# A change to a kernel

A Trainium2 kernel in raw Bass. Each change is traced through the code before it is run; then its result is given, and at the end why.

## The inputs

From the reference program:

~~~python
D_MODEL = 1024
BATCH = 1
SEQ = 512
DEPTH = 2
GRID_W = 64
CTX_LEN = 256
N_MIXERS = 2
N_FNET_LAYERS = (DEPTH + 1) // 2
N_RWKV_LAYERS = DEPTH // 2
N_VRES_LAYERS = N_RWKV_LAYERS - 1
FNET_GROUPS = 4
FNET_GROUP_DIM = D_MODEL // FNET_GROUPS
HEAD_SIZE = 64
N_HEADS = D_MODEL // HEAD_SIZE
D_DECAY_LORA = 64
D_AAA_LORA = 64
D_MV_LORA = 32
D_GATE_LORA = 128
N_DIRS = 2
N_EXPERTS = 16
D_EXPERT = 1024
CAPACITY_FACTOR = 2
NORM_EPS = 1e-6
LNX_EPS = 64e-5
HEAD_DIM = 64
N_GROUP_HEADS = 4
GROUP_WIDTH = N_GROUP_HEADS * HEAD_DIM
MIX_WIDTH = 4 * GROUP_WIDTH
MLA_Q_RANK = 256
MLA_KV_RANK = 128
MLA_NOPE = 64
MLA_ROPE = 32
MLA_V = 64
SWA_KV_HEADS = 2
SWA_WINDOW = 128
IDX_HEADS = 8
IDX_DIM = 32
DSA_TOPK = 256
FOX_HEADS = 4
D_FF = 4 * D_MODEL
ROPE_THETA = 10000.0
Q_BLOCK = 128
EPS = 1e-6
IN_WIDTH = sum(IN_SPLITS)
_drawn_inputs = setup_inputs
def setup_inputs(seed=0):
    out = dict(first_inputs(seed))
    for name, value in second_inputs(seed + 1).items():
        if name != "x":
            out[name + "_2"] = value
    return out
def setup_inputs(seed=0):
    import zlib
    import numpy as np
    out = dict(_drawn_inputs(seed))
    spreads = {}
    factors = {'ada_b': 3.033,
     'fnet_bo': 7.535,
     'rw_w1': 3.38,
     'rw_w2': 3.361,
     'rw_lnx_b': 8.0,
     'mla_q_norm_2': 8.0,
     'mla_kv_norm_2': 5.794,
     'swa_sinks_2': 8.0,
     'fox_b_f_2': 3.88}
    for name, (base, spread) in spreads.items():
        noise = np.random.default_rng([zlib.crc32(name.encode()), seed]).standard_normal(out[name].shape)
        drawn = base * np.exp(spread * noise) if base else spread * noise
        out[name] = __import__('jax').numpy.asarray(drawn.astype(out[name].dtype))
    for name, factor in factors.items():
        out[name] = (out[name] * factor).astype(out[name].dtype)
    return out
~~~

## The kernel

This version passes the check below. Parts that the changes do not touch are left out, as marked.

~~~python
import concourse.bass as bass
from concourse import mybir
from contextlib import ExitStack, contextmanager
import itertools
import math
import numpy as np
D = 1024
KT = D // 128
NX, NC = 512, 256
NE = 16
CAPX, CAPC = 2 * NX // NE, 2 * NC // NE
FILL = CAPX + CAPC
HALF = 512
RING = 3
ADA_SLABS, FNET_SLABS, EXPERT_SLABS, RWKV_SLABS, LAYER_SLABS = 12, 3, 6, 9, 24
# ... lines 16 to 20 left out
HEADS = 4
# ... lines 22 to 26 left out
_n = 0
# ... lines 28 to 33 left out
_n = 0
# ... lines 35 to 42 left out
_n = 0
# ... lines 44 to 48 left out
FN = {}
_n = 0
for _name, _w in [("C", 2 * 129), ("S", 2 * 128), ("cx", 2 * 257), ("cc", 129), ("sx", 2 * 255), ("sc", 127), ("alt", 386), ("w128", 1024)]:
    FN[_name] = (_n, _n + _w)
# ... lines 53 to 60 left out
RK_PE, RK_DVE, RK_ACT, RK_POOL = [], [], [], []
LV_DVE, LV_ACT, LV_POOL = [], [], []
# ... lines 63 to 94 left out
    _k, _rest = _name[0], _name[1:]
# ... lines 96 to 106 left out
    elif _k in ("bc", "y"):
# ... lines 108 to 113 left out
        _d, _l, _g = _rest
# ... lines 115 to 135 left out
AT_PE, AT_DVE, AT_ACT = [], [], []
# ... lines 137 to 166 left out
    _k = _name[0]
# ... lines 168 to 178 left out
class Steps:
    def __init__(self, order):
        self.order, self.last = order, 0
    def next(self, *name):
        at = place_in(self.order, name)
        n, self.last = at - self.last, at
        assert n > 0, name
        return n
    def one(self, *name):
        n = self.next(*name)
        assert n == 1, name
        return n
    def rest(self):
        n, self.last = len(self.order) - self.last, 0
        return n
# ... lines 194 to 197 left out
    def at(self, more=0):
        v = self.n + more
        for i, per in self.loops:
            v = i * per + v
        return v
# ... lines 203 to 207 left out
EX_DVE = {
    True: ["hid0", "putc", "hid1", "ys0", "ys1",
           "sx0", "sx1", "sx2", "sx3", "sc0", "sx4", "sx5", "sx6", "sx7", "sc1"],
# ... lines 211 to 218 stand in the diff
    True: {
# ... lines 220 to 238 left out
def place_in(order, name):
    return order.index(name) + 1
# ... lines 241 to 244 left out
        self.bank, self.width = 0, 8
        self.doubled = False
        self.first = False
    def add(self, name):
        self.t[name].n += 1
        return 1
    def next(self, name):
        self.t[name].n += 1
        return self.t[name].at()
    def first_bank(self):
        self.bank = 0
        return self.t["filled"].at()
# ... lines 257 to 260 left out
    def next_bank(self):
        self.bank += 1
        return self.K.banks[(self.bank - 1) % self.width]
# ... lines 264 to 266 left out
    def slot(self):
        name = self.source()
        return self.t[name].n % RING + (RING if name == "more" else 0)
    def landed(self):
        turn = self.t[self.source()]
        v = 16 * (turn.n // RING + 1)
        for i, per in turn.loops:
            v = i * (16 * per // RING) + v
        return v
    def next_slab(self):
        at = self.slot()
        self.t[self.source()].n += 1
        return (self.K.first_ring if self.first else self.K.ring)[at]
    @contextmanager
    def loop(self, name, turns):
        first = {k: t.n for k, t in self.t.items()}
        with self.eng.Fori(0, turns) as i:
            for k, t in self.t.items():
                t.loops.append((i, PER.get(name, {}).get(k, 0)))
            yield i
            for k, t in self.t.items():
                t.loops.pop()
                got = t.n - first[k]
                if got and got != PER.get(name, {}).get(k, 0):
                    self.K.wrong.add((name, k, got))
                if got:
                    t.n = first[k] + PER.get(name, {}).get(k, 0) * turns
def build(nc, slabs_d, vecs_d, tabs1_d, tabs2_d, aux_d, lora_d, x_d, ctx_d, out_d, kv_d):
# ... lines 295 to 299 left out
    with stack:
        def sb(name, shape):
            return stack.enter_context(nc.sbuf_tensor(name, shape, f32))
        def sem(name):
            return stack.enter_context(nc.semaphore(name))
        ring = [sb(f"ring{s}", [128, KT, HALF]) for s in range(RING)]
        resx, resc = sb("resx", [128, KT, NX]), sb("resc", [128, KT, NC])
        hx, hc = sb("hx", [128, KT, NX]), sb("hc", [128, KT, NC])
        vecs, tabs1 = sb("vecs_sb", [128, NVEC]), sb("tabs1_sb", [128, NTAB1])
        mod = sb("mod", [128, 2, 6, KT, 2])
        mods = mod[:, :, :, :, :].rearrange("p l j k c -> p (l j k) c")
        cell = sb("cell", [1, 1])[:, :]
        tiny = sb("tiny", [128, 1])[:, :]
        work = sb("work", [128, WORK])
        PB = stack.enter_context(nc.psum_tensor("bank", [128, 8, 512], f32))
        P = [PB[:, i, :] for i in range(8)]
        slab_loaded = [sem(f"slab_loaded{s}") for s in range(2 * RING)]
# ... lines 317 to 320 left out
        norm_dve, norm_act, norm_pe, norm_pool = (sem(n) for n in ("norm_dve", "norm_act", "norm_pe", "norm_pool"))
        final_squared, gain_squared, final_added, final_summed = (sem(n) for n in ("final_squared", "gain_squared", "final_added", "final_summed"))
        squares_added, early_added = sem("squares_added"), sem("early_added")
        late_summed, late_copied, late_turned, late_placed, late_ready = (sem(n) for n in ("late_summed", "late_copied", "late_turned", "late_placed", "late_ready"))
        mix_filled, mix_drained = sem("mix_filled"), sem("mix_drained")
        ff_pe, ff_act, ff_drained, ff_made, ff_pool, ff_turned = (sem(n) for n in ("ff_pe", "ff_act", "ff_drained", "ff_made", "ff_pool", "ff_turned"))
# ... lines 327 to 332 stand in the diff
        asked, answered, tables_loaded, aux_loaded, stored = (sem(n) for n in ("asked", "answered", "tables_loaded", "aux_loaded", "stored"))
# ... lines 334 to 336 left out
        def vec(name):
            return vecs[:, VEC[name][0]:VEC[name][1]]
# ... lines 339 to 348 left out
        def flat(t):
            return t[:, :, :].rearrange("p a b -> p (a b)")
        ident, ones, headones = tab("ident"), tab("ones"), tab("headones")
# ... lines 352 to 354 left out
        norm_g = vec("norm_g").rearrange("p (l j k) -> p l j k", l=2, j=2)
        mixes = vec("mix").rearrange("p (j k) -> p j k", j=6)
        rwp = vec("rwp").rearrange("p (q j) -> p q j", q=KT + 1)
        router = vec("router").rearrange("p (l k e) -> p l k e", l=2, k=KT)
        layer2 = vec("layer2").rearrange("p (l j) -> p l j", l=2)
        segx = (resx, hx, NX, 0)
        segc = (resc, hc, NC, 1)
        sqx, sqc = cut(work, 0, KT, NX), cut(work, KT * NX, KT, NC)
        rstd = cut(work, KT * (NX + NC), NX + NC)
# ... lines 364 to 370 stand in the diff
        AO, o = cut(work, o, 3, 4 * 128), o + 12 * 128
# ... lines 372 to 375 left out
        w128, o = cut(work, o, D), o + D
        assert o <= 16384
        ux, uc = cut(work, 16384, KT, NX), cut(work, 16384 + KT * NX, KT, NC)
        wsum = [cut(work, 16384 + 4096 * q, 8, HALF) for q in range(2)]
        o = 16384 + 8192
        nyq, o = cut(work, o, KT, 2), o + 2 * KT
        ghalf, o = cut(work, o, KT, 2), o + 2 * KT
        ngate, o = cut(work, o, KT, 2), o + 2 * KT
# ... lines 384 to 393 left out
        slot, o = cut(work, o, 768), o + 768
# ... lines 395 to 406 left out
        index = stack.enter_context(nc.sbuf_tensor("index", [128, 2], mybir.dt.uint32))
# ... lines 408 to 413 left out
        best, best_place = slot[0:48, 0:CAPX], slot[0:48, CAPX:2 * CAPX]
        places_x, gates_x, places_c, gates_c = (slot[:, 2 * CAPX + NE // 2 * q:2 * CAPX + NE // 2 * (q + 1)] for q in range(4))
        before = KT * (NX + NC) + NX + NC
        wide_router, before = cut(work, before, 2, KT, 32), before + 2 * KT * 32
        logit_shift, before = cut(work, before, 6, NE), before + 6 * NE
        less_shift, before = work[0:NE, before:before + 2], before + 2
        token_root, before = cut(work, before, 6), before + 6
# ... lines 421 to 432 left out
        used = o
# ... lines 434 to 523 left out
        S, o = cut(work, o, HEADS, NX), o + HEADS * NX
# ... lines 525 to 561 left out
        spread, o = cut(tabs1, o, 256), o + 256
# ... lines 563 to 572 left out
        lows, sums, esink = ([cut(hcf, o + at + HEADS * j, HEADS) for j in range(2)] for at in (0, 8, 16))
# ... lines 574 to 598 left out
        def ex_count(order, l, i, name, first=0):
# ... lines 600 to 608 left out
        def ex_bank(l, name):
            return P[EX_BANK[l == 0][name][0]]
# ... lines 611 to 616 stand in the diff
        def wide(what, half):
            if what == "r":
# ... lines 619 to 622 left out
        def rk_done(engine, p, *name):
            order = {"pe": RK_PE, "dve": RK_DVE, "act": RK_ACT, "pool": RK_POOL}[engine]
            return {"pe": rk_pe, "dve": rk_dve, "act": rk_act, "pool": rk_pool}[engine], rk_count(order, p, name)
        def lv_done(engine, p, *name):
            order = {"lvd": LV_DVE, "lva": LV_ACT, "lvp": LV_POOL}[engine]
# ... lines 628 to 648 left out
        lv_dve, lv_act, lv_pool = (sem(n) for n in ("lv_dve", "lv_act", "lv_pool"))
        block = stack.enter_context(nc.Block())
        @block.sync
# ... lines 652 to 659 stand in the diff
                at = n % (2 * RING)
                sp.dma_start(K.ring[at].rearrange("p a b -> p (a b)") if at >= RING else flat(ring[at]), slabs_d[first]).then_inc(slab_loaded[at], 16)
            def load_first(n, first):
                at = (n - ADA_SLABS - FNET_SLABS) % (2 * RING)
                sp.dma_start(K.first_ring[at].rearrange("p a b -> p (a b)") if at > RING else flat(K.first_ring[at]), slabs_d[first]).then_inc(slab_loaded[at], 16)
            def single(first, last, apart):
                for n in range(first, last):
                    sp.wait_ge(slab_used, n + 1 - apart)
                    load(n + RING)
            def experts(l, first, apart):
                others = {1: ("act", "g0"), 3: ("dve", "hid0"), 5: ("act", "g1"), 7: ("dve", "hid1"), 10: ("dve", "ys0"), 11: ("dve", "ys1")}
                def pair(i, last=False):
                    by_pe = 0
                    for q in range(12):
                        if q in others:
                            engine, step = others[q]
# ... lines 676 to 688 left out
            for n in range(RING):
                load(n)
            e0 = ADA_SLABS + FNET_SLABS + LATE_SLABS
            m0 = e0 + NE * EXPERT_SLABS
# ... lines 693 to 703 stand in the diff
            sp.wait_ge(*rt_done("dve", "rows"))
            sp.dma_start(token_places, tabs1_d[:, TAB1["places"][0]:TAB1["places"][1]]).then_inc(places_loaded, 16)
            for n in range(f0, e0):
                sp.wait_ge(slab_used, n + 1)
# ... lines 708 to 750 left out
        def _(pe):
            me = Side(pe, K)
            t = me.t
            def mm(out, lhsT, rhs, k, n):
                return pe.matmul(out, lhsT, rhs, start=(k == 0), stop=(k == n - 1))
            def square_sum(k, parts):
                pe.wait_ge(norm_act, me.next("na"))
                for sq, b, n in parts:
                    m = mm(b[:, 0:n], ones, sq[:, k, 0:n], k, KT)
                if k == KT - 1:
                    m.then_inc(norm_pe, me.add("np"))
# ... lines 762 to 772 left out
            def kept_warm(b, n, width=512):
                for _ in range(n):
                    pe.matmul(b[:, 0:width], ident, tabs1[:, 0:width], start=True, stop=True)
# ... lines 776 to 786 left out
            def dense(segs, first=None, again=None):
# ... lines 788 to 799 left out
                pe.drain().then_inc(slab_used, 1)
            def dense_summed(segs, parts, n):
                for half in range(2):
                    dense(segs, again=(norm_dve, me.t["nd"].at(1)))
# ... lines 804 to 820 stand in the diff
                bank, q = (P[4], n) if n < 4 else (P[5], n - 4) if n < 6 else (P[2], n - 6) if n < 10 else (P[4], n - 10)
                for k in range(KT):
                    for g in range(4):
                        m = mm(bank[32 * g:32 * g + 32, 128 * q:128 * q + 128], cs[:, k, :], w[:, k, 128 * g:128 * g + 128], k, KT)
                if n in (3, 5, 9, 11):
                    m.then_inc(late_summed, 1)
                pe.drain().then_inc(slab_used, 1)
            def late_rows_turned(part):
                b, first, count = late_parts[part]
# ... lines 830 to 859 stand in the diff
                        pe.wait_ge(drained, me.reused())
                    b = me.next_bank()
                    name, wide_ = ("S", 128) if part is AO else ("C", 129)
                    for q in range(2):
                        for k in range(2):
# ... lines 865 to 867 left out
                            if i == 4:
# ... lines 869 to 875 stand in the diff
                mm(b[0:n, 0:257], of(AN)[0:2, :], fn("alt")[0:2, 0:257], 0, 3)
# ... lines 877 to 880 left out
            for g in range(4):
                for part in range(2):
# ... lines 883 to 887 left out
                    else:
                        mm(b[:, 0:255], AO[:, 0, 128 * g:128 * g + 128], fn("sx", 0, 255), 0, 2)
                        mm(b[:, 0:255], AO[0:127, 1, 128 * g:128 * g + 128], fn("sx", 1, 255)[0:127, :], 1, 2)
# ... lines 891 to 901 stand in the diff
            def raw_logits(tiles):
                pe.wait_ge(norm_dve, me.t["nd"].at(max(tiles) + 1))
                for h, b, n, j in ((resx, P[4], NX, 0), (resc, P[5], NC, 1)):
                    for k in tiles:
# ... lines 906 to 912 stand in the diff
                    for j in range(2):
                        m = mm(P[5][:, 16 + NE * j:16 + NE * j + NE], less_shift[:, j:j + 1].to_broadcast([NE, 128]), ident[0:NE, 0:NE], 0, 1)
                    m.then_inc(rt_pe, rt.one("spread"))
                if f == 6:
# ... lines 917 to 923 stand in the diff
                    b = me.next_bank()
                    n = 386 if part == 0 else 382
# ... lines 926 to 932 stand in the diff
            added_squares(1, [(sqx, P[6], NX), (sqc, P[7], NC)])
            raw_logits(range(4, KT)).then_inc(rt_pe, rt.one("raw"))
# ... lines 935 to 937 left out
            def first_routing():
# ... lines 939 to 976 left out
                def spread(b, at, rows, count, table, places):
# ... lines 978 to 982 left out
                spread(P[7], 0, of_x, CAPX, best_place, x_places)
                spread(P[7], 32, of_c, CAPC, best_place, c_places).then_inc(rt_pe, rt.one("index"))
                spread(P[6], 8, of_x, CAPX, best, x_places)
# ... lines 986 to 992 stand in the diff
                else:
# ... lines 994 to 1726 left out
        def _(act):
            me = Side(act, K)
            t = me.t
            def tile_square(k, segs, wait=True):
                if wait:
                    act.wait_ge(norm_dve, me.next("nd"))
                for res, sq in segs:
                    m = act.activation(sq[:, k, :], res[:, k, :], ACT.Square)
                m.then_inc(norm_act, me.add("na"))
            def tile_squares(segs, wait=True):
                for k in range(KT):
                    tile_square(k, segs, wait)
            def root(root, parts):
                act.wait_ge(norm_pe, me.next("np"))
                at = 0
                for b, n in parts:
                    act.activation(root[:, at:at + n], b[:, 0:n], ACT.Ln, bias=tiny, scale=1.0 / D)
                    at += n
                act.drain()
                act.activation(root[:, 0:at], root[:, 0:at], ACT.Exp, scale=-0.5).then_inc(norm_act, me.add("na"))
            def shifts(segs, l, which):
                for k in range(KT):
                    act.wait_ge(norm_dve, me.next("nd"))
                    for h, j in segs:
# ... lines 1751 to 1773 stand in the diff
                act.wait_ge(late_summed, summed)
                act.activation(late[first // LATE_SLABS][:, first % LATE_SLABS:first % LATE_SLABS + n, :].rearrange("p a b -> p (a b)"), bank[:, 0:128 * n], ACT.Copy).then_inc(late_copied, 1)
            def first_routing():
                rt = Steps(RT_ACT)
# ... lines 1778 to 2172 left out
        def _(v):
            me = Side(v, K)
            t = me.t
            def pass_on():
                v.memset(cell, 0.0)
            def tt(out, a, b, op):
                v.tensor_tensor(out, a, b, op)
            def ts(out, a, s1, op0, s2=None, op1=None):
                if op1 is None:
                    v.tensor_scalar(out, a, s1, None, op0)
                else:
                    v.tensor_scalar(out, a, s1, s2, op0, op1)
            def stt(out, a, s, b, op0, op1):
                v.scalar_tensor_tensor(out, a, s, b, op0, op1)
            def bc(x, *shape):
                return x.to_broadcast(list(shape))
# ... lines 2189 to 2191 left out
            def scaled(segs, root, gain):
                for k in range(KT):
# ... lines 2194 to 2197 left out
                    m.then_inc(norm_dve, me.add("nd"))
            def modulated(l, which):
                return lambda k, j: mod[:, l, 3 * which + 1, k, j:j + 1]
# ... lines 2201 to 2235 stand in the diff
            tt(nyq, nyq, mod[:, 0, 0, :, :], ALU.add)
# ... lines 2237 to 2249 stand in the diff
                    b = me.next_bank()
                    w = 256 if part is AO else 258
# ... lines 2252 to 2257 stand in the diff
                    v.wait_ge(filled, me.next("filled"))
                    b = me.next_bank()
                    v.tensor_copy(dst[:, g, :], b[:, 0:n]).then_inc(drained, 1)
            v.wait_ge(filled, me.next("filled"))
            v.tensor_copy(FM[0:4, :], me.next_bank()[0:4, 0:386]).then_inc(drained, 1)
# ... lines 2263 to 2268 stand in the diff
            for f in range(KT):
                if f == 4:
                    v.wait_ge(*rt_done("pe", "spread"))
# ... lines 2272 to 2274 left out
                for part in range(2):
                    v.wait_ge(filled, me.next("filled"))
                    b = me.next_bank()
                    for res, n, j, at in ((resx, NX, 0, 0), (resc, NC, 1, (257, 255)[part])):
                        half = n // 2
                        first, last = res[:, f, part:half + 1 - part], res[:, f, n - 1:half:-1]
                        near = b[:, at:at + half + 1 - 2 * part]
                        far = near[:, 1:half] if part == 0 else near
# ... lines 2283 to 2293 left out
                v.tensor_tensor(expert_strips[:, NX:768], P[5][:, 0:NC], rstd[:, NX:768], ALU.mult).then_inc(rt_dve, rt.one("rows"))
# ... lines 2295 to 2300 left out
                v.tensor_tensor(aff, aff, bc(amax.unsqueeze(2), 128, 6, NE), ALU.subtract).then_inc(rt_dve, rt.one("less"))
# ... lines 2302 to 2306 left out
                v.tensor_tensor(aff, aff, bc(amax.unsqueeze(2), 128, 6, NE), ALU.mult).then_inc(rt_dve, rt.one("soft"))
# ... lines 2308 to 2320 left out
                v.tensor_copy(best_place[32:48, 0:CAPC], best_index[32:48, 0:CAPC]).then_inc(rt_dve, rt.one("best"))
                v.wait_ge(*rt_done("pe", "index"))
                v.tensor_copy(index_x[:, :], P[7][:, 0:8])
                v.tensor_scalar(index_c[:, :], P[7][0:2 * CAPC, 32:40], float(NX), None, ALU.add).then_inc(rt_dve, rt.one("index"))
# ... lines 2325 to 2329 left out
                v.tensor_copy(index_kept[:, :], P[6][0:CAPX, 16:16 + NE]).then_inc(rt_dve, rt.one("tables"))
# ... lines 2331 to 2613 left out
                v.tensor_tensor(Bc[d][:, cs_, :], p3, bc(ETd[d][:, cs_].unsqueeze(2), 128, GC, CH), ALU.mult).then_inc(rk_dve, rk.one("bc", d, b))
# ... lines 2615 to 2731 left out
                v.scalar_tensor_tensor(resx[:, f, :], b[:, :], mod[:, 1, 2, f, 0:1], resx[:, f, :], ALU.mult, ALU.add).then_inc(norm_dve, me.add("nd"))
# ... lines 2733 to 2752 left out
            with me.loop("layer", 2) as l:
# ... lines 2754 to 2821 left out
                v.drain().then_inc(asked, me.add("asked"))
                ts(sink, pv[:, 19:23], -1.0, ALU.mult)
                v.drain()
# ... lines 2825 to 2831 stand in the diff
                tt(lf, VT[:, :, TM_W - 4:TM_W], bc(pv[:, 23:27].unsqueeze(1), 128, 4, 4), ALU.add)
# ... lines 2833 to 2901 left out
                    v.tensor_tensor(resx[:, f, :], resx[:, f, :], b[:, :], ALU.add).then_inc(norm_dve, me.add("nd"))
# ... lines 2903 to 2935 left out
                for c in range(2):
# ... lines 2937 to 2949 left out
                    for j in range(4):
                        near, far = slice(0, 256), slice(256, 512)
# ... lines 2952 to 2958 left out
            scaled([(resx, hx, NX, 0)], rstd2, lambda k, j: vec("final2")[:, k:k + 1])
        @block.gpsimd
# ... lines 2961 to 2986 stand in the diff
                        pool.drain()
                    pool.wait_ge(norm_act, me.t["na"].at(k + 1))
# ... lines 2989 to 3025 left out
                pool.tensor_tensor(rows, rows, vec("ada_b")[:, first:first + n].unsqueeze(2).to_broadcast([128, n, 2]), ALU.add)
# ... lines 3027 to 3095 left out
                    pool.tensor_tensor(s3, a["a11"], a["a21"], ALU.subtract).then_inc(ff_pool, 1)
                    pool.tensor_tensor(s1, a["a21"], a["a22"], ALU.add).then_inc(ff_pool, 1)
                    pool.drain()
                    pool.tensor_tensor(s2, s1, a["a11"], ALU.subtract).then_inc(ff_pool, 1)
# ... lines 3100 to 3175 left out
        half = d // 2
# ... lines 3177 to 3196 left out
        lo = FN[name][0]
        for j, at in enumerate(range(0, a.shape[0], 128)):
# ... lines 3199 to 3204 left out
    for name, T, at in (("x", 512, 0), ("c", 256, 257)):
        half = T // 2
# ... lines 3207 to 3212 left out
def lay_out(i):
# ... lines 3214 to 3218 left out
    def add(w):
        nonlocal n
        k, cols = w.shape
        for c in range(0, cols, 512):
            part = w[:, c:c + 512]
            slabs[n].reshape(128, 8, 512)[:, 0:k // 128, 0:part.shape[1]] = part.reshape(k // 128, 128, -1).transpose(1, 0, 2)
            n += 1
    def moe(l):
        nonlocal n
        for e in range(0, NE, 2):
# ... lines 3229 to 3237 left out
                halves("moe_wu", h)
            first = n
# ... lines 3240 to 3252 stand in the diff
    add(np.concatenate([g["rw_w1"][0, 0], g["rw_w1"][0, 1], g["rw_a1"][0, 1], g["rw_a1"][0, 0], g["rw_g1"][0]], 1))
# ... lines 3254 to 3266 left out
    order = np.concatenate([dv[128:], cw, df, cqi, np.zeros(116, int), np.tile(cki, 4), acq, ackv, np.tile(akr, 4), bk, bq[swap],
# ... lines 3268 to 3296 left out
        "ada_b": tiles(g["ada_b"]), "norm_g": tiles(g["norm_g"]), "fnet_bo": tiles(g["fnet_bo"]),
# ... lines 3298 to 3322 left out
~~~

## The check

Each version is built for the chip and then run in the instruction-level simulator with its race detector on. The run must end, and the outputs must be finite and agree with the reference within bounds. A version can fail by a data race, a semaphore race, a deadlock, NaN or inf, wrong values, a read of memory that it has not written, or a refusal by the build. The simulator fills memory that was never written with NaN and refuses most reads of bytes that still belong to an earlier tile.

## Change 1, to the kernel above

~~~diff
--- before.py
+++ after.py
@@ -211,8 +211,12 @@
     False: ["xs0", "xs1", "putx", "hid0", "hid1", "ys0", "ys1"] + [f"sx{_f}" for _f in range(8)],
 }
 XS_BANK = {"xs0": 2, "xs1": 3, "xsc0": 0, "xsc1": 1}
+AD_PE = [("sums",)] + [(_n, _g) for _g in range(3) for _n in ("summed", "turned")]
+AD_DVE = [("context",)] + [("added", _k) for _k in range(4)] + [("folded",)] + [("mod", _g) for _g in range(3)]
+AD_ACT = [("copied", _g) for _g in range(3)]
+FRONT = ["a0", "a1", "a2", "a3", "a4", "a5", "w0", "w1", "a6", "a7", "a8", "a9", "tables", "a10", "a11"]
 RT_PE = [(_n,) for _n in ("shift", "spread", "raw", "root", "logits", "gates", "index", "tables")]
-RT_DVE = [(_n,) for _n in ("router", "shift", "spread", "rows", "less", "soft", "best", "index", "tables")]
+RT_DVE = [(_n,) for _n in ("shift", "router", "spread", "rows", "less", "soft", "best", "index", "tables")]
 RT_ACT = [(_n,) for _n in ("root", "exp")]
 EX_ACT = ["g0", "g1", "T0", "T1"]
 EX_BANK = {
@@ -327,6 +331,7 @@
         tok_filled, tok_drained, rows_stored = (sem(n) for n in ("tok_filled", "tok_drained", "rows_stored"))
         scattered, rows_back = (sem(n) for n in ("scattered", "rows_back"))
         gathered, pool_steps = (sem(n) for n in ("gathered", "pool_steps"))
+        ad_pe, ad_dve, ad_act, x_loaded, context_loaded, waves_loaded = (sem(n) for n in ("ad_pe", "ad_dve", "ad_act", "x_loaded", "context_loaded", "waves_loaded"))
         rt_pe, rt_dve, rt_act, places_loaded = (sem(n) for n in ("rt_pe", "rt_dve", "rt_act", "places_loaded"))
         xs_filled, xs_drained, xs_drained_act = (sem(n) for n in ("xs_filled", "xs_drained", "xs_drained_act"))
         slab_used, filled, drained, fed, mix_used = (sem(n) for n in ("slab_used", "filled", "drained", "fed", "mix_used"))
@@ -364,7 +369,8 @@
         sqx0, sqc0 = cut(work, 8192, KT, NX), cut(work, 8192 + KT * NX, KT, NC)
         sqx3 = cut(work, 8192, KT, NX)
         gate_bias = cut(work, WORK - 2 * KT, KT, 2)
-        adarow = work[:, 0:ADA_SLABS * 128]
+        waves = work[:, 0:FN["S"][1]]
+        adarow = work[:, 1024:1024 + ADA_SLABS * 128]
         cs = cut(work, WORK - 2 * KT - KT * 32, KT, 32)
         o = 8192
         AE, o = cut(work, o, 3, 4 * 129), o + 12 * 129
@@ -611,6 +617,9 @@
         def rt_done(engine, name):
             order, count = {"pe": (RT_PE, rt_pe), "dve": (RT_DVE, rt_dve), "act": (RT_ACT, rt_act)}[engine]
             return count, place_in(order, (name,))
+        def ad_done(engine, *name):
+            order, count = {"pe": (AD_PE, ad_pe), "dve": (AD_DVE, ad_dve), "act": (AD_ACT, ad_act)}[engine]
+            return count, place_in(order, name)
         MIX = {"w": 1, "a": 4, "g": 5, "k": 2, "v": 3, "r": 0}
         LORA = [(0, NC, NX, "w"), (1, 0, NC, "w"), (2, NC, NX, "a"), (3, 0, NC, "a"), (4, NC, NX, "g")]
         WIDE = [(what, half) for what in "kvr" for half in range(2)]
@@ -652,8 +661,9 @@
         def _(sp):
             sp.dma_start(vecs[:, :], vecs_d).then_inc(tables_loaded, 16)
             sp.dma_start(tabs1[:, :], tabs1_d[:, 0:NTAB1]).then_inc(tables_loaded, 16)
-            sp.dma_start(resx[:, :, :], x_d.rearrange("(k p) t -> p k t", p=128)).then_inc(tables_loaded, 16)
-            sp.dma_start(resc[:, :, :], ctx_d.rearrange("(k p) t -> p k t", p=128)).then_inc(tables_loaded, 16)
+            sp.dma_start(resx[:, :, :], x_d.rearrange("(k p) t -> p k t", p=128)).then_inc(x_loaded, 16)
+            sp.dma_start(resc[:, :, :], ctx_d.rearrange("(k p) t -> p k t", p=128)).then_inc(context_loaded, 16)
+            sp.dma_start(waves, slabs_d[FRONT.index("tables")][:, 0:FN["S"][1]]).then_inc(waves_loaded, 16)
             def load(n, first=None):
                 sp.dma_start(flat(ring[n % RING]), slabs_d[n] if first is None else slabs_d[first]).then_inc(slab_loaded[n % RING], 16)
             def load_six(n, first):
@@ -693,11 +703,22 @@
             r0 = m0 + LATEST_SLABS
             e1 = r0 + RWKV_SLABS
             l0 = e1 + NE * EXPERT_SLABS
-            single(0, ADA_SLABS, 0)
             f0 = ADA_SLABS + FNET_SLABS
+            used = 0
+            for n in range(f0 - RING):
+                if FRONT[n] in ("w0", "w1"):
+                    sp.wait_ge(norm_pool, 2 + int(FRONT[n][1]))
+                else:
+                    used += 1
+                    sp.wait_ge(slab_used, used)
+                load(n + RING)
             sp.wait_ge(*rt_done("pe", "shift"))
             load_first(f0 + RING, f0 + RING)
-            single(ADA_SLABS, f0, 0)
+            sp.wait_ge(norm_pool, 4)
+            for n in range(f0 - RING, f0):
+                used += 1
+                sp.wait_ge(slab_used, used)
+                load(n + RING)
             sp.wait_ge(*rt_done("pe", "raw"))
             load_first(f0 + RING + 1, f0 + RING + 1)
             load_first(f0 + RING + 2, f0 + RING + 2)
@@ -804,17 +825,26 @@
                 added_squares(n, parts)
                 last_squares([KT - 1], parts)
                 kept_warm(P[1], 1 if n > 2 else 2)
-            pe.wait_ge(tables_loaded, 64)
-            pe.wait_ge(answered, 1)
-            pe.wait_ge(fed, me.next("fed"))
+            ad = Steps(AD_PE)
+            pe.wait_ge(tables_loaded, 32)
+            kept_warm(P[0], 6)
             def ada_slab(n):
                 pe.wait_ge(slab_loaded[me.slot()], me.landed())
                 w = me.next_slab()
+                q = n % 4
                 for k in range(KT):
                     for g in range(4):
-                        m = mm(P[n][32 * g:32 * g + 32, 0:128], cs[:, k, :], w[:, k, 128 * g:128 * g + 128], k, KT)
-                m.then_inc(filled, me.add("filled"))
+                        m = mm(P[7][32 * g:32 * g + 32, 128 * q:128 * q + 128], cs[:, k, :], w[:, k, 128 * g:128 * g + 128], k, KT)
+                if q == 3:
+                    m.then_inc(ad_pe, ad.one("summed", n // 4))
                 pe.drain().then_inc(slab_used, 1)
+            def ada_turned(g):
+                pe.wait_ge(*ad_done("act", "copied", g))
+                if g:
+                    pe.wait_ge(*ad_done("dve", "mod", g - 1))
+                for q in range(4):
+                    m = pe.transpose(P[6][:, 128 * q:128 * q + 128], adarow[:, (4 * g + q) * 128:(4 * g + q + 1) * 128], ident)
+                m.then_inc(ad_pe, ad.one("turned", g))
             def late_slab(n):
                 pe.wait_ge(slab_loaded[me.slot()], me.landed())
                 w = me.next_slab()
@@ -830,30 +860,29 @@
                 for q in range(count):
                     m = pe.transpose(b[:, 128 * q:128 * q + 128], late[(first + q) // LATE_SLABS][:, (first + q) % LATE_SLABS, :], ident)
                 m.then_inc(late_turned, 1)
-            for n in range(RING):
+            pe.wait_ge(*ad_done("dve", "context"))
+            for k in range(4):
+                mm(P[5][:, 0:NC], ones, sqc0[:, k, :], k, 4)
+            for k in range(4):
+                pe.wait_ge(*ad_done("dve", "added", k))
+                m = mm(P[4][:, :], ones, sqx0[:, k, :], k, 4)
+            m.then_inc(ad_pe, ad.one("sums"))
+            me.t["na"].n += 1 + 2 * KT
+            me.t["nd"].n += KT
+            pe.wait_ge(answered, 1)
+            pe.wait_ge(fed, me.next("fed"))
+            for n in range(4):
                 ada_slab(n)
-            for k in range(KT):
-                square_sum(k, [(sqx0, P[6], NX), (sqc0, P[7], NC)])
-            me.t["na"].n += 1 + KT
-            me.t["nd"].n += KT
-            with me.loop("ada", ADA_SLABS // RING - 1):
-                for n in range(RING):
-                    pe.wait_ge(drained, me.t["filled"].at(1 - RING))
-                    ada_slab(n)
-            pe.wait_ge(fed, me.next("fed"))
-            pe.wait_ge(drained, me.first_bank())
-            for n in range(0, ADA_SLABS, 4):
-                b = me.next_bank()
-                for q in range(4):
-                    m = pe.transpose(b[:, 128 * q:128 * q + 128], adarow[:, (n + q) * 128:(n + q + 1) * 128], ident)
-                m.then_inc(filled, me.add("filled"))
-            pe.wait_ge(drained, me.first_bank())
-            pe.wait_ge(slab_loaded[me.slot()], me.landed())
-            w = me.next_slab()
-            wf = w[:, :, :].rearrange("p a b -> p (a b)")
+                if n < 3:
+                    kept_warm(P[0], 2)
+            ada_turned(0)
+            me.first_bank()
+            me.width = 6
+            pe.wait_ge(waves_loaded, 16)
             def fn(name, a=None, n=None):
                 lo, hi = FN[name]
-                return wf[:, lo:hi] if a is None else wf[:, lo + a * n:lo + (a + 1) * n]
+                whole = waves if name in "CS" else tables
+                return whole[:, lo:hi] if a is None else whole[:, lo + a * n:lo + (a + 1) * n]
             for pair in range(2):
                 for i, (src, at, n, part, _) in enumerate(FN_TILES):
                     if me.reuses():
@@ -869,7 +898,17 @@
                                 scaled(kt)
                             m = mm(b[0:n, wide_ * q:wide_ * (q + 1)], src[:, kt, at:at + n], fn(name, k, wide_), k, 2)
                     m.then_inc(filled, me.add("filled"))
+                for n in (4, 5) if pair == 0 else ():
+                    ada_slab(n)
+            me.t["slab"].n += 2
+            ada_slab(6)
+            ada_slab(7)
             pe.wait_ge(fed, me.next("fed"))
+            ada_turned(1)
+            ada_slab(8)
+            ada_slab(9)
+            pe.wait_ge(slab_loaded[me.slot()], me.landed())
+            tables = flat(me.next_slab())
             pe.wait_ge(drained, me.first_bank())
             def even(b, of):
                 n = 128 if of(AE[:, 0, :]).free_size() == 128 else 4
@@ -891,11 +930,16 @@
                         mm(b[:, 255:382], AO[0:127, 2, 128 * g:128 * g + 128], fn("sc")[0:127, :], 0, 1).then_inc(filled, me.add("filled"))
             pe.wait_ge(drained, me.reused())
             even(me.next_bank(), lambda a: a.rearrange("p (g f) -> p g f", g=4)[:, :, 128])
+            pe.drain().then_inc(slab_used, 1)
+            ada_slab(10)
+            ada_slab(11)
             rt = Steps(RT_PE)
             pe.wait_ge(drained, me.t["filled"].at(-3))
+            pe.wait_ge(*ad_done("dve", "mod", 1))
             for k in range(KT):
                 m = mm(P[5][0:NE, 0:2], router[:, 0, k, :], mod[:, 0, 3, k, :], k, KT)
             m.then_inc(rt_pe, rt.one("shift"))
+            ada_turned(2)
             pe.wait_ge(fed, me.next("fed"))
             pe.wait_ge(drained, me.first_bank())
             me.width = 4
@@ -906,7 +950,6 @@
                         s = 32 * (k % 4)
                         m = pe.matmul(b[s:s + 32, 0:n], wide_router[:, j, k, :], h[:, k, :], start=(k < 4), stop=(k >= 4))
                 return m
-            me.t["slab"].n += 2
             for f in range(KT):
                 if f == 2:
                     pe.wait_ge(*rt_done("dve", "shift"))
@@ -917,7 +960,7 @@
                     pe.wait_ge(*rt_done("dve", "spread"))
                     raw_logits(range(4))
                 if f % 4 == 0:
-                    pe.wait_ge(norm_pool, 3 + f // 4)
+                    pe.wait_ge(norm_pool, 4)
                 for part in range(2):
                     if me.reuses():
                         pe.wait_ge(drained, me.reused())
@@ -926,7 +969,7 @@
                     for g in range(4):
                         m = mm(b[:, 0:n], wsum[part][:, 4 * (f // 4) + g, 128 * (f % 4):128 * (f % 4) + 128], (FE, FO)[part][:, g, :], g, 5 - part)
                         if f == 4 and part == 1 and g == 0:
-                            m.then_inc(slab_used, 3)
+                            m.then_inc(slab_used, 2)
                     if part == 0:
                         m = mm(b[:, 0:n], w128[0:4, 128 * f:128 * f + 128], FM[0:4, :], 4, 5)
                     m.then_inc(filled, me.add("filled"))
@@ -986,7 +1029,7 @@
                 spread(P[6], 40, of_c, CAPC, best, c_places)
                 mm(P[6][0:CAPX, 16:16 + NE], best_place[of_x, :], ident[of_x, of_x], 0, 1).then_inc(rt_pe, rt.one("tables"))
                 pe.wait_ge(tok_drained, 12)
-                kept_warm(P[1], 12)
+                kept_warm(P[1], 4)
             def moe(l, ctx):
                 if ctx:
                     first_routing()
@@ -1751,23 +1794,37 @@
                         m = act.activation(h[:, k, :], h[:, k, :], ACT.Identity, bias=mod[:, l, 3 * which, k, j:j + 1])
                     m.then_inc(norm_act, me.add("na"))
             both = [(resx, sqx), (resc, sqc)]
-            act.wait_ge(tables_loaded, 64)
+            act.wait_ge(tables_loaded, 32)
             act.wait_ge(fed, 1)
             act.activation(cs[:, :, 0:2], vec("c").rearrange("p (k j) -> p k j", j=2), ACT.Silu)
             act.drain().then_inc(answered, me.add("answered"))
             act.preload_act_table_set("natural_log_exp_and_others")
-            tile_squares([(resx, sqx0), (resc, sqc0)], wait=False)
-            root(rstd, [(P[6], NX), (P[7], NC)])
-            act.wait_ge(norm_pool, 2)
-            act.wait_ge(asked, me.next("asked"))
+            ad = Steps(AD_ACT)
+            def ada_copied(g):
+                act.wait_ge(*ad_done("pe", "summed", g))
+                act.activation(adarow[:, 512 * g:512 * g + 512], P[7][:, :], ACT.Copy).then_inc(ad_act, ad.one("copied", g))
+            act.wait_ge(x_loaded, 16)
+            for k in range(4):
+                for half in range(2):
+                    tile_square(k + 4 * half, [(resx, sqx0)], wait=False)
+            act.wait_ge(*ad_done("pe", "sums"))
+            for at, b, n in ((0, P[4], NX), (NX, P[5], NC)):
+                act.activation(rstd[:, at:at + n], b[:, 0:n], ACT.Ln, bias=tiny, scale=1.0 / D)
+            act.drain()
+            act.activation(rstd[:, :], rstd[:, :], ACT.Exp, scale=-0.5).then_inc(norm_act, me.add("na"))
+            ada_copied(0)
+            act.wait_ge(*ad_done("dve", "mod", 0))
             for k in range(KT):
                 act.activation(hx[:, k, 0:256], hx[:, k, 0:256], ACT.Identity, bias=mod[:, 0, 0, k, 0:1], scale=ghalf[:, k, 0:1])
                 act.activation(hx[:, k, 257:512], hx[:, k, 257:512], ACT.Copy, scale=ghalf[:, k, 0:1]).then_inc(norm_act, me.add("na"))
             me.t["nd"].n += KT
+            ada_copied(1)
+            act.wait_ge(asked, me.next("asked"))
             for k in range(KT):
                 act.activation(resx[:, k, :], resx[:, k, :], ACT.Identity, bias=gate_bias[:, k, 0:1])
                 act.activation(resc[:, k, :], resc[:, k, :], ACT.Identity, bias=gate_bias[:, k, 1:2])
             act.drain().then_inc(answered, me.add("answered"))
+            ada_copied(2)
             tile_squares(both)
             root(rstd, [(P[6], NX), (P[7], NC)])
             def late_copy(bank, first, n, summed):
@@ -2201,35 +2258,39 @@
             v.memset(cs, 0.0)
             v.memset(tiny, 1e-6)
             v.drain().then_inc(fed, me.add("fed"))
-            v.wait_ge(tables_loaded, 64)
             t["answered"].n += 1
-            for n in range(RING):
-                v.wait_ge(filled, me.next("filled"))
-                v.tensor_copy(adarow[:, n * 128:(n + 1) * 128], P[n][:, 0:128])
-                v.drain().then_inc(drained, 1)
-            with me.loop("ada", ADA_SLABS // RING - 1) as i:
-                for n in range(RING):
-                    v.wait_ge(filled, me.next("filled"))
-                    pass_on()
-                    v.tensor_copy(adarow[:, bass.ds((i + 1) * (RING * 128) + n * 128, 128)], P[n][:, 0:128])
-                    v.drain().then_inc(drained, 1)
-            v.drain().then_inc(fed, me.add("fed"))
-            me.first_bank()
-            for n in range(0, ADA_SLABS, 4):
-                v.wait_ge(filled, me.next("filled"))
-                b = me.next_bank()
-                tt(mods[:, 4 * n:4 * n + 16, :], b[:, :].rearrange("p (q r) -> p q r", r=32)[:, :, 0:2],
-                   bc(vec("ada_b")[:, 4 * n:4 * n + 16].unsqueeze(2), 128, 16, 2), ALU.add)
-                v.drain().then_inc(drained, 1)
-            for j in range(2):
+            ad = Steps(AD_DVE)
+            v.wait_ge(context_loaded, 16)
+            tt(sqc0, resc[:, :, :], resc[:, :, :], ALU.mult)
+            v.drain()
+            v.tensor_tensor(sqc0[:, 0:4, :], sqc0[:, 0:4, :], sqc0[:, 4:8, :], ALU.add).then_inc(ad_dve, ad.one("context"))
+            for k in range(4):
+                v.wait_ge(norm_act, 2 * k + 2)
+                v.tensor_tensor(sqx0[:, k, :], sqx0[:, k, :], sqx0[:, k + 4, :], ALU.add).then_inc(ad_dve, ad.one("added", k))
+            v.wait_ge(norm_act, KT + 1)
+            tt(ux, resx[:, :, :], bc(rstd[:, 0:NX].unsqueeze(1), 128, KT, NX), ALU.mult)
+            v.drain()
+            half = NX // 2
+            near, far = ux[:, :, 1:half], ux[:, :, NX - 1:half:-1]
+            tt(hx[:, :, 1:half], near, far, ALU.add)
+            tt(hx[:, :, half + 1:NX], near, far, ALU.subtract)
+            tt(hx[:, :, 0:1], ux[:, :, 0:1], ux[:, :, 0:1], ALU.add)
+            v.tensor_tensor(nyq[:, :, 0:1], ux[:, :, half:half + 1], ux[:, :, half:half + 1], ALU.add).then_inc(ad_dve, ad.one("folded"))
+            def modulation(g):
+                v.wait_ge(*ad_done("pe", "turned", g))
+                v.wait_ge(tables_loaded, 32)
+                tt(mods[:, 16 * g:16 * g + 16, :], P[6][:, :].rearrange("p (q r) -> p q r", r=32)[:, :, 0:2],
+                   bc(vec("ada_b")[:, 16 * g:16 * g + 16].unsqueeze(2), 128, 16, 2), ALU.add)
+                v.drain()
+            def gained(j):
                 m = mod[:, 0, 3 * j + 1, :, :]
-                stt(m, m, 1.0, bc(norm_g[:, 0, j, :].unsqueeze(2), 128, KT, 2), ALU.add, ALU.mult)
+                return v.scalar_tensor_tensor(m, m, 1.0, bc(norm_g[:, 0, j, :].unsqueeze(2), 128, KT, 2), ALU.add, ALU.mult)
+            modulation(0)
+            gained(0)
             v.drain()
-            tt(gate_bias, bc(vec("fnet_bo").unsqueeze(2), 128, KT, 2), mod[:, 0, 2, :, :], ALU.mult)
-            ts(ngate, mod[:, 0, 2, :, :], -1.0, ALU.mult)
-            ts(ghalf, mod[:, 0, 1, :, :], 0.5, ALU.mult)
-            v.drain().then_inc(asked, me.add("asked"))
-            v.wait_ge(norm_pool, 2)
+            v.tensor_scalar(ghalf, mod[:, 0, 1, :, :], 0.5, None, ALU.mult).then_inc(ad_dve, ad.one("mod", 0))
+            v.drain()
+            v.wait_ge(norm_pool, 1)
             me.t["na"].n += 1 + 2 * KT
             tt(nyq, nyq, ghalf, ALU.mult)
             v.drain()
@@ -2237,13 +2298,8 @@
             for k in range(KT):
                 v.tensor_scalar(hc[:, k, 0:128], hc[:, k, 0:128], ghalf[:, k, 1:2], mod[:, 0, 0, k, 1:2], ALU.mult, ALU.add)
                 v.tensor_scalar(hc[:, k, 129:256], hc[:, k, 129:256], ghalf[:, k, 1:2], None, ALU.mult).then_inc(norm_dve, me.add("nd"))
-            rt = Steps(RT_DVE)
-            v.memset(wide_router[:, :, :, :], 0.0)
-            v.drain()
-            for j in range(2):
-                m = v.tensor_tensor(wide_router[:, j, :, 0:NE], router[:, 0, :, :], bc(mod[:, 0, 4, :, j:j + 1], 128, KT, NE), ALU.mult)
-            m.then_inc(rt_dve, rt.one("router"))
             me.first_bank()
+            me.width = 6
             for pair in range(2):
                 for _, _, n, part, j in FN_TILES:
                     v.wait_ge(filled, me.next("filled"))
@@ -2252,6 +2308,12 @@
                     dst = part[0:n, w * pair:w * pair + w] if j is None else part[0:n, j, w * pair:w * pair + w]
                     v.tensor_copy(dst, b[0:n, 0:w]).then_inc(drained, 1)
             v.drain().then_inc(fed, me.add("fed"))
+            modulation(1)
+            tt(gate_bias, bc(vec("fnet_bo").unsqueeze(2), 128, KT, 2), mod[:, 0, 2, :, :], ALU.mult)
+            v.tensor_scalar(ngate, mod[:, 0, 2, :, :], -1.0, None, ALU.mult).then_inc(ad_dve, ad.one("mod", 1))
+            v.drain().then_inc(asked, me.add("asked"))
+            rt = Steps(RT_DVE)
+            v.memset(wide_router[:, :, :, :], 0.0)
             me.first_bank()
             for g in range(4):
                 for dst, n in ((FE, 386), (FO, 382)):
@@ -2263,6 +2325,12 @@
             v.drain().then_inc(fed, me.add("fed"))
             v.wait_ge(*rt_done("pe", "shift"))
             v.tensor_copy(less_shift, P[5][0:NE, 0:2]).then_inc(rt_dve, rt.one("shift"))
+            modulation(2)
+            gained(1).then_inc(ad_dve, ad.one("mod", 2))
+            v.drain()
+            for j in range(2):
+                m = v.tensor_tensor(wide_router[:, j, :, 0:NE], router[:, 0, :, :], bc(mod[:, 0, 4, :, j:j + 1], 128, KT, NE), ALU.mult)
+            m.then_inc(rt_dve, rt.one("router"))
             me.first_bank()
             me.width = 4
             v.wait_ge(answered, me.next("answered"))
@@ -2825,7 +2893,7 @@
                 segs = [(resx, hx, NX, 0)]
                 rooted()
                 scaled(segs, rstd2, lambda k, j: pv[:, k:k + 1])
-                v.wait_ge(tables_loaded, 80)
+                v.wait_ge(tables_loaded, 48)
                 taken("cqi0", ("x", "cqi0"))
                 taken("cqi1", ("x", "cqi1"))
                 v.wait_ge(*at_done("act", l, "vtb", 1))
@@ -2961,26 +3029,26 @@
         def _(pool):
             me = Side(pool, K)
             pool.wait_ge(norm_act, KT + 1)
-            for res, u, n, at in ((resx, ux, NX, 0), (resc, uc, NC, NX)):
-                pool.tensor_tensor(u, res[:, :, :], rstd[:, at:at + n].unsqueeze(1).to_broadcast([128, KT, n]), ALU.mult)
+            pool.tensor_tensor(uc, resc[:, :, :], rstd[:, NX:NX + NC].unsqueeze(1).to_broadcast([128, KT, NC]), ALU.mult)
             pool.drain()
-            for u, h, n, j in ((ux, hx, NX, 0), (uc, hc, NC, 1)):
-                half = n // 2
-                near, far = u[:, :, 1:half], u[:, :, n - 1:half:-1]
-                pool.tensor_tensor(h[:, :, 1:half], near, far, ALU.add)
-                pool.tensor_tensor(h[:, :, half + 1:n], near, far, ALU.subtract)
-                pool.tensor_tensor(h[:, :, 0:1], u[:, :, 0:1], u[:, :, 0:1], ALU.add)
-                pool.tensor_tensor(nyq[:, :, j:j + 1], u[:, :, half:half + 1], u[:, :, half:half + 1], ALU.add).then_inc(norm_pool, 1)
+            half = NC // 2
+            near, far = uc[:, :, 1:half], uc[:, :, NC - 1:half:-1]
+            pool.tensor_tensor(hc[:, :, 1:half], near, far, ALU.add)
+            pool.tensor_tensor(hc[:, :, half + 1:NC], near, far, ALU.subtract)
+            pool.tensor_tensor(hc[:, :, 0:1], uc[:, :, 0:1], uc[:, :, 0:1], ALU.add)
+            pool.tensor_tensor(nyq[:, :, 1:2], uc[:, :, half:half + 1], uc[:, :, half:half + 1], ALU.add).then_inc(norm_pool, 1)
             pool.drain()
-            me.t["slab"].n = ADA_SLABS
-            pool.wait_ge(slab_loaded[me.slot()], me.landed())
-            pool.tensor_copy(w128[0:4, :], flat(me.next_slab())[0:4, FN["w128"][0]:FN["w128"][1]])
-            pool.wait_ge(norm_dve, KT)
+            pool.wait_ge(*ad_done("dve", "folded"))
+            me.t["slab"].n = FRONT.index("w0")
             for half in range(2):
                 pool.wait_ge(slab_loaded[me.slot()], me.landed())
                 w = me.next_slab()
                 pool.tensor_tensor(wsum[0][:, 4 * half:4 * half + 4, :], w[:, 0:4, :], w[:, 4:8, :], ALU.add)
-                pool.tensor_tensor(wsum[1][:, 4 * half:4 * half + 4, :], w[:, 0:4, :], w[:, 4:8, :], ALU.subtract).then_inc(norm_pool, 1)
+                pool.tensor_tensor(wsum[1][:, 4 * half:4 * half + 4, :], w[:, 0:4, :], w[:, 4:8, :], ALU.subtract)
+                pool.drain().then_inc(norm_pool, 1)
+            me.t["slab"].n = FRONT.index("tables")
+            pool.wait_ge(slab_loaded[me.slot()], me.landed())
+            pool.tensor_copy(w128[0:4, :], flat(me.next_slab())[0:4, FN["w128"][0]:FN["w128"][1]]).then_inc(norm_pool, 1)
             def squares_summed(tiles, parts):
                 for k in tiles:
                     if k > 1:
@@ -3240,13 +3308,15 @@
             halves("moe_wd", 0)
             halves("moe_wd", 1)
             slabs[[first + 1, first + 2]] = slabs[[first + 2, first + 1]]
-    add(g["ada_w"][0])
+    add(g["ada_w"][0][:, 0:6 * HALF])
     wo = g["fnet_wo"][0].reshape(4, 256, D)
+    far = np.concatenate([np.zeros((4, 1, D), f), wo[:, 255:128:-1]], 1)
+    add(np.concatenate([wo[:, 0:128].reshape(512, D), far.reshape(512, D)], 0))
+    add(g["ada_w"][0][:, 6 * HALF:10 * HALF])
     slabs[n] = fnet
     slabs[n][0:4, FN["w128"][0]:FN["w128"][1]] = wo[:, 128]
-    far = np.concatenate([np.zeros((4, 1, D), f), wo[:, 255:128:-1]], 1)
     n += 1
-    add(np.concatenate([wo[:, 0:128].reshape(512, D), far.reshape(512, D)], 0))
+    add(g["ada_w"][0][:, 10 * HALF:])
     add(g["ada_w"][1][:, 0:LATE_SLABS * HALF])
     moe(0)
     add(g["ada_w"][1][:, LATE_SLABS * HALF:])
~~~

### Trace

1. Hunks in order.
 - Orders: new AD_PE, AD_DVE, AD_ACT and FRONT (15 slabs); RT_DVE swaps "router" and "shift".
 - Six new semaphores. `waves` is work 0:514; `adarow` moves to work 1024:2560. `ad_done` is added.
 - Sync: split load semaphores, a waves DMA, a new front loop.
 - PE: ada sums go to P[7], transposes to P[6], norm sums to P[4]/P[5]; FN banks have width 6; ada slabs are interleaved; the `slab_used` bump falls from 3 to 2; warm-up counts change.
 - ACT: half-ordered squares, `ada_copied`, reordered waits.
 - DVE: context squares, pair adds, the x fold, modulation in three groups; `tables_loaded` goes from 80 to 48.
 - Pool: only the context fold, then wsum, then w128.
 - `lay_out`: slab order.

2. Layout against FRONT. `0:6*HALF` gives slabs 0-5. The 1024x1024 `wo` matrix gives 6 and 7, `6*HALF:10*HALF` gives 8-11, fnet is 12, and the rest is 13 and 14. FRONT has w0 at 6, w1 at 7, "tables" at 12. The waves DMA reads `slabs_d[12]` columns 0:514, and C plus S is 258+256 = 514. These agree.

3. Sync loop by hand. n=0..5 waits `slab_used` 1..6 and loads 3..8. n=6 waits `norm_pool` 2 and loads 9 into slot 0, which held w0. n=7 waits 3 and loads 10. n=8..11 wait used 7..10 and load 11..14. The tail waits used 11, 12, 13 and loads 15..17. Could slab 15 overwrite tables (slot 0) while Pool copies w128? `sp.wait_ge(norm_pool, 4)` precedes it, and increment 4 is on that copy. PE's tables reads end at `pe.drain().then_inc(slab_used, 1)`, the eleventh.

4. PE slab counter: 0..5, then `+= 2` gives 8, ada 6-9 take 8..11, tables 12, the last two 13 and 14, ending at 15. Pool: w0 is slot 0 at 16*(6//3+1)=48 (loads 0, 3, 6); tables is slot 0 at 80 (0, 3, 6, 9, 12). Increments on `slab_used`: 12 ada + 1 tables + 2 at f==4 = 15, so the later wait `n + 1` from 16 still fits.

5. Does the interleaving deadlock? PE reaches slab 9 (ada 7) only if Pool has summed w0. Pool needs "folded", emitted by DVE before any modulation. "folded" needs rstd, which needs PE "sums", which needs context and the four adds; none of these needs an ada slab. ACT's `ada_copied(1)` waits for ada 7, which follows the FN tiles, whose hx scaling ACT has already issued. `asked` comes from DVE after modulation(1), which needs turned 1, which needs copied 1; ACT issues copied 1 before waiting for `asked`. Copied 2 needs ada 11, and PE waits for it after "shift", when everything ACT waits for is done. No cycle appears.

6. Step orders. PE emits sums, summed 0, turned 0, summed 1, turned 1, summed 2, turned 2, as in AD_PE. DVE emits context, four added, folded, mod 0..2. RT_DVE: shift, then router, then spread; PE waits for "spread" (count 3) before `raw_logits`, so the router write is covered.

7. Norm sums. ACT squares in order 0,4,1,5,...; DVE waits `2*k+2`, so tiles k and k+4 are both done. Four matmuls then cover all eight tiles. ACT increments 8 squares, 1 root and 8 scalings, 17 in all, and PE's `+= 1 + 2 * KT` is 17. `norm_pe` loses one increment from PE and one `next` from ACT together. resx has no direct DVE wait, but `norm_act` carries ACT's `x_loaded`; Pool's resc read follows DVE's `context_loaded` through "context", "sums" and `norm_act`.

8. PSUM. P[7]: each q has its own 128 columns, four quadrants. A start at q=1 clears bits of q=0, which is finished; the Trainium skill's PSUM page says only bits are cleared, not data. Is ada 4 writing while ACT reads group 0? `ada_turned(0)` waited for copied 0 first; likewise ada 8. P[6]: turned g waits for mod g-1. P[4]/P[5] sums are read by ACT before copied 0, and PE takes that wait before any FN tile.

9. Bank width 6. FN tiles are guarded by `me.reuses()` and `me.reused()`. In the even/odd section nine tiles now use banks 0..5,0,1,2, so tiles 6 and 7 reuse P[0] and P[1], which width 8 did not. The start of that loop, where a guard would stand, is left out; nothing printed shows it missing, and no finding is taken from it. The later tile has its printed wait. For shift in P[5], `filled.at(-3)` is the sixth of nine, exactly bank 5's tile.

10. SBUF overlaps. adarow and waves lie under sqx (0:4096). ACT's `tile_squares(both)` waits for `norm_dve` 9, which DVE gives only after f-loop tiles that PE issues after turned 2; the reads are over. wsum lies on ux and uc: Pool drains its uc use and waits "folded", the last DVE read of ux. rstd at 6144 and wide_router at 6912 lie past adarow's end at 2560. The AE family over sqx0 is written after PE's sums.

11. DVE and ACT data. Group g carries chunks 2g and 2g+1: shift and scale in 0, gate and the second shift in 1, the second scale in 2. gate_bias uses chunk 2 after modulation(1); PE's shift uses chunk 3 after mod 1; `gained(1)` uses chunk 4 after modulation(2). Drains stand between dependent DVE steps. ACT alters resx and resc after `asked`, which follows DVE's own resx read and `norm_pool` 1, Pool's last resc use.

12. Counters left: DVE gives `fed` 1, 2, 3 and PE takes 1, 2, 3. `tables_loaded` counts two DMAs, 32, then 48. `norm_pool` totals 4 as before, and `pool.drain().then_inc` covers both wsum writes. `fn` resolves "C" and "S" to `waves`; `tables` is assigned before the first other name. vecs reads by DVE follow `tables_loaded` 32.

13. No fault follows from the printed lines. The riskiest new access is the narrower bank cycle: FN reuse is closed by `pe.wait_ge(drained, me.reused())`, and the unprinted loop start in the even/odd part remains the main doubt. If that guard were missing, a PSUM data race would come first. The forecast is a pass.

Verdict before the run: it passes the check (chance of passing: 82 in 100).

### Result

The version passed the check. It also gave the right result on a Trainium2 chip.

## Why change 1 passed

A near version failed with a data race:

~~~text
PsumBankConflict: PSUM bank conflict (core 0): PE WRITE(bank) and the earlier Activation READ(bank) both use PSUM bank 7, partitions 0-31, and nothing orders them: the earlier instruction is Activation instruction #30 and engine PE is only synchronized with Activation instructions through #29.
Prior Instruction I-15537 : ACT Activation wait:S[ad_pe]>=4 out=[dt.float32@work_set+1536:[[25344, 128], [1, 512]]] in=[dt.float32@bank_set+3584:[[4096, 128], [1, 512]], 0, 1, 0] func=ActivationFunctionType.Copy  update:S[ad_act]++1
[cut]
~~~

From that version to this one:

~~~diff
--- before.py
+++ after.py
@@ -905,6 +905,6 @@
             ada_slab(7)
             pe.wait_ge(fed, me.next("fed"))
+            ada_turned(1)
             ada_slab(8)
-            ada_turned(1)
             ada_slab(9)
             pe.wait_ge(slab_loaded[me.slot()], me.landed())
~~~

The change puts all three groups of ada sums into one bank, P[7], and ACT copies each group out before the next group may enter. The tightest place is `ada_slab(8)`: q = 8 % 4 = 0, so it rewrites columns 0:128 of the bank that `ada_copied(1)` reads whole.

What keeps it right is the first line of `ada_turned(1)`, `pe.wait_ge(*ad_done("act", "copied", g))`. PE issues it before `ada_slab(8)`, so the copy has finished.

The near version had these two calls the other way round. Its message names the reader: `S[ad_pe]>=4` is ("summed", 1), the fourth entry of AD_PE; output 1536 is 1024 + 512, group 1; input 3584 is 7 * 512, bank 7. PE was synchronized with ACT through #29 and the copy is #30. The PE writer is very likely the first matmul of `ada_slab(8)`, g = 0, partitions 0-31; the message does not name it.

The rule comes from the message and from the Trainium skill's PSUM page: two engines must not touch one bank and quadrant unordered, and on the chip two such accesses at the same time raise PSUM_COLLISION. The near version on a chip: not run. Groups 0 and 2 are safe likewise: `ada_turned(0)` precedes `ada_slab(4)`; no ada slab follows `ada_slab(11)`, and `ada_turned(2)` precedes the later printed sums into P[7], `(sqc, P[7], NC)`.

The trace in hindsight. Step 8 decided it: "`ada_turned(0)` waited for copied 0 first; likewise ada 8" is the very wait whose lateness broke the near version. Recounted: `slab_used` 12 + 1 + 2 = 15, `norm_pool` 1 + 2 + 1 = 4, and nine even/odd tiles with `filled.at(-3)` the sixth. Step 13 calls the narrower bank cycle the riskiest access, while the near failure was in P[7]. Step 9 rested on a left-out loop start, as it said; the simulator pass settles that doubt for the simulator, and the chip gave the right result.

To carry over. When successive groups of matmuls reuse one PSUM bank that another engine copies out, check that PE's wait for the copy is issued before the next group's first matmul, not merely before the step that uses the copied data.
